# A change to a kernel

A Trainium2 kernel in Tile. Each change is traced through the code before it is run; then its result is given, and at the end why.

## The inputs

From the reference program:

~~~python
D_MODEL = 1024
BATCH = 1
SEQ = 256
DEPTH = 2
HEAD_DIM = 64
DIL_PATTERNS = ((128, 1), (512, 4), (2048, 16))
DIL_HEADS = 4
N_DIL_SUB = DIL_HEADS * len(DIL_PATTERNS)
DIL_QKV = N_DIL_SUB * HEAD_DIM
DIL_OUT = DIL_HEADS * HEAD_DIM
DIL_BLOCK = 64
WIN_HALF = 128
WIN_BLOCK = 128
WIN_Q = D_MODEL
WIN_Q_HEADS = WIN_Q // HEAD_DIM
WIN_KV_HEADS = 4
WIN_KV = WIN_KV_HEADS * HEAD_DIM
N_BRANCH = 2
SPLITS = (DIL_QKV, 2 * DIL_QKV, 3 * DIL_QKV,
          3 * DIL_QKV + WIN_Q, 3 * DIL_QKV + WIN_Q + WIN_KV, 3 * DIL_QKV + WIN_Q + 2 * WIN_KV)
IN_COLS = 3 * DIL_QKV + WIN_Q + 2 * WIN_KV + N_BRANCH * D_MODEL
N_EXPERTS = 16
CAPACITY_FACTOR = 2
D_EXPERT = 1024
RMS_EPS = 1e-6
NEG_INF = -1e30
DEPTH_2 = 1
CTX_LEN = 256
GRID_W = 64
EPS = 1e-6
HG_HEADS = 4
HG_DK = 128
HG_DV = 128
HG_KDIM = HG_HEADS * HG_DK
HG_WIDTH = HG_HEADS * HG_DV
CHUNK = 32
HY_WIDTH = 512
HY_SHORT = 3
HY_EMB = 33
HY_FILTER_HIDDEN = 64
HY_FILTER_SCALE = 0.05
HY_DECAY_TARGET = 1e-2
N_GROUPS = 4
def setup_inputs(seed=0):
    out = dict(first_inputs(seed))
    for name, value in second_inputs(seed + 1).items():
        if name != "x":
            out[name + "_2"] = value
    return out
def setup_inputs(seed=0):
    import zlib
    import numpy as np
    out = dict(_drawn_inputs(seed))
    spreads = {}
    factors = {'norm_mix': 3.988,
     'b_gate': 3.061,
     'sink_logit': 21.448,
     'norm_final': 3.023,
     'ctx_2': 7.644,
     'c_ctx_2': 8.0,
     'ada_b_2': 3.36,
     'norm1_g_2': 4.618,
     'norm2_g_2': 3.179,
     'hgrn_lb_2': 7.467,
     'hgrn_norm_g_2': 8.0,
     'hy_conv_b_2': 8.0,
     'hy_filt_b1_2': 6.34,
     'hy_filt_freq1_2': 8.0,
     'hy_filt_b2_2': 5.881,
     'hy_filt_freq2_2': 8.0,
     'hy_d_2': 2.736,
     'moe_router_g_b_2': 21.634,
     'moe_router_e_b_2': 38.272}
    for name, (base, spread) in spreads.items():
        noise = np.random.default_rng([zlib.crc32(name.encode()), seed]).standard_normal(out[name].shape)
        drawn = base * np.exp(spread * noise) if base else spread * noise
        out[name] = __import__('jax').numpy.asarray(drawn.astype(out[name].dtype))
    for name, factor in factors.items():
        out[name] = (out[name] * factor).astype(out[name].dtype)
    return out
~~~

## The kernel

This version passes the check below. Parts that the changes do not touch are left out, as marked.

~~~python
from contextlib import ExitStack, nullcontext
from itertools import islice
import numpy as np
import concourse.bass as bass
import concourse.tile as tile
from concourse import mybir
F = mybir.dt.float32
FR = mybir.dt.float32r
I32 = mybir.dt.int32
AF = mybir.ActivationFunctionType
OP = mybir.AluOpType
AX = mybir.AxisListType
PSUM = bass.MemoryType.PSUM
T, D = 256, 1024
KD = D // 128
L = 2
NE, CAP = 16, 32
EPS = 1e-6
PW = 2048
BIG = -1e33
HG = 4
NG, EG, CAP2 = 4, 8, 32
NE2 = NG * EG
FE = 512
TWO_PI = (6.28125, 0.00193500518798828125, 3.01991598196e-07)
MAGIC = 12582912.0
class Core:
    def __init__(self, ctx, tc, A):
        self.tc, self.nc, self.A = tc, tc.nc, A
        self.const = ctx.enter_context(tc.tile_pool(name="const", bufs=1))
        self.sb = ctx.enter_context(tc.tile_pool(name="sb", bufs=1))
        self.ps = ctx.enter_context(tc.tile_pool(name="ps", bufs=1, space=PSUM))
        self.flip = self.nsplit = self.nchunk = 0
        self.after = nullcontext
        self.idle, self.pre = (), []
    def load(self, name, shape, dt=F):
        t = self.const.tile(shape, dt, name=name)
        self.nc.sync.dma_start(out=t, in_=self.A[name])
        return t
    def chunk(self, src, parts=1):
        t = self.sb.tile([128, PW], F, name="w", tag="W", bufs=PLACES)
        n = src.shape[1] // parts
        for i in range(parts):
            self.sent = self.nc.sync.dma_start(out=t[:, i * n:(i + 1) * n], in_=src[:, i * n:(i + 1) * n])
        return t
    def next_chunk(self, src, parts=1):
        return self.pre.pop(0) if self.pre else self.chunk(src, parts)
    def fetch(self, out, src):
        with self.tc.issue_after(self.sent.ins):
            self.sent = self.nc.sync.dma_start(out=out, in_=self.A[src] if isinstance(src, str) else src)
    def bank(self, tag):
        return self.ps.tile([128, 512], F, name=tag, tag=tag, bufs=BANKS[tag])
    def t(self, shape, name, bufs=1, tag=None, dt=F):
        tag = tag or name
        if tag in WHOLE:
            tag, bufs = "W", PLACES
        return self.sb.tile(shape, dt, name=name, tag=tag, bufs=bufs)
    def copy(self, out, in_, scale=None, eng=None):
        if eng is None:
            eng = self.flip
            self.flip ^= 1
        if eng:
            if scale is None:
                self.nc.scalar.activation(out, in_, AF.Copy)
            else:
                self.nc.scalar.activation(out, in_, AF.Identity, scale=scale)
        elif scale is None:
            self.nc.vector.tensor_copy(out, in_)
        else:
            self.nc.vector.tensor_scalar(out, in_, scale, None, op0=OP.mult)
    def split(self, src):
        nc, n = self.nc, self.nsplit
        self.nsplit += 1
        hi = self.t([128, 512], "wh", 3, dt=FR)
        lo = self.t([128, 512], "wl", 3, dt=FR)
        self.hi = nc.scalar.activation(hi, src, AF.Copy)
        (nc.gpsimd if n in self.idle or n % 4 == 3 else nc.vector).tensor_tensor(lo, src, hi.bitcast(F), OP.subtract)
        return hi, lo
    def split_to(self, hi, lo, src, scale=None):
        nc = self.nc
        if scale is None:
            nc.scalar.activation(hi, src, AF.Copy)
            nc.vector.tensor_tensor(lo, src, hi.bitcast(F), OP.subtract)
        else:
            nc.scalar.activation(hi, src, AF.Identity, scale=scale)
            nc.vector.scalar_tensor_tensor(lo, src, scale, hi.bitcast(F), op0=OP.mult, op1=OP.subtract)
    def turn(self):
        return self.tc.issue_after(self.hi.ins)
    def mm3(self, out, l, r, start, stop):
        mm = self.nc.tensor.matmul
        mm(out, lhsT=l[0], rhs=r[0], start=start, stop=False)
        mm(out, lhsT=l[0], rhs=r[1], start=False, stop=False)
        mm(out, lhsT=l[1], rhs=r[0], start=False, stop=stop)
    def col_blocks(self, *args):
        for _ in self.col_steps(*args):
            pass
    def col_steps(self, w, nk, x, emit, b0=0):
        p = None
        for g in range(w.shape[1] // 512):
# ... lines 100 to 108 left out
            yield
    def row_blocks(self, *args):
        for _ in self.row_steps(*args):
            pass
    def row_steps(self, ws, x, emit, tag):
        p = [self.bank(tag), self.bank(tag)]
        k, nk = 0, sum(w.shape[1] for w in ws) // 512
# ... lines 116 to 123 left out
        for tt in range(2):
            emit(tt, p[tt])
    def rstd(self, src, n=D, dve=True, tag="P"):
        nc = self.nc
        ss = self.t([128, 2, 2], "ss", 2)
# ... lines 129 to 141 left out
        return r
    def normed(self, src):
        hn = self.t([128, 2, D], "hn")
        rs = self.rstd(src)
        self.nc.vector.tensor_scalar(hn[:, 0, :], src[:, 0, :], rs[:, 0:1], None, op0=OP.mult)
        self.nc.scalar.activation(hn[:, 1, :], src[:, 1, :], AF.Identity, scale=rs[:, 1:2])
        return hn
    def transposed(self, hn, emit, kbs=range(0, KD, 2), banks=("tp",)):
        for kb in kbs:
            p = self.bank(banks[kb // 2 % len(banks)])
            for j in range(2):
                for tt in range(2):
                    self.nc.tensor.transpose(p[:, j * 256 + tt * 128:j * 256 + tt * 128 + 128],
                                             hn[:, tt, (kb + j) * 128:(kb + j + 1) * 128], self.ident)
            for j in range(2):
                emit(kb + j, p[:, j * 256:(j + 1) * 256])
    def pair(self, name):
        return [self.t([128, KD, T], name + i, tag="hT" + i, dt=FR) for i in "ab"]
class Quarters:
    shape = (128, PW)
    def __init__(self, tiles):
        self.tiles = tiles
    def __getitem__(self, at):
        i, o = divmod(at[1].start, 512)
        return self.tiles[i][:, o:o + at[1].stop - at[1].start]
class Ahead:
    def __init__(self, K, h):
        self.K, self.h = K, h
        self.steps = self.run()
    def start(self):
        K = self.K
        self.x = K.pair("hT")
        self.qk = [K.t([128, 8, T], n) for n in ("qa", "qb")]
        self.V = K.t([128, 2, 1024], "V")
        self.Ga, self.Gb = K.t([128, 8, T], "Ga", tag="G"), K.t([128, 8, T], "Gb", tag="hgw")
        self.raw = K.t([128, 8, T], "raw", tag="x")
    def dest(self, j):
        for t, n, o in ((self.qk[0], 4, 0), (self.qk[1], 2, 0), (self.raw, 4, 0), (self.qk[1], 1, 4), (self.Ga, 4, 0), (self.Gb, 4, 0)):
            if j < n:
                return t[:, o + 2 * j:o + 2 * j + 2, :]
            j -= n
    def turned(self, q):
        K, x = self.K, self.x
        K.transposed(self.h, lambda kb, p: K.split_to(x[0][:, kb, :], x[1][:, kb, :], p, K.gmix[:, 1, kb:kb + 1]),
                     (2 * q,))
    def keep(self, q, to, p):
        if q == 0:
            self.K.copy(to, p)
        else:
            self.K.nc.vector.tensor_add(to, p, to)
    def pairs(self, q, c, done=None):
        K, x = self.K, self.x
# ... lines 194 to 207 left out
    def rows(self, q, done=None):
        K, x = self.K, self.x
        w = K.chunk(K.A["wk"][q, 4])
        for c in range(2):
            s = [K.split(w[:, (2 * kk + c) * 512:(2 * kk + c + 1) * 512]) for kk in range(2)]
            for tt in range(2):
                p = K.bank("mm")
                sl = slice(tt * 128, (tt + 1) * 128)
                for kk in range(2):
                    K.mm3(p, (x[0][:, 2 * q + kk, sl], x[1][:, 2 * q + kk, sl]), s[kk], kk == 0, kk == 1)
                to = self.V[:, tt, c * 512:(c + 1) * 512]
                self.keep(q, to, p)
                if done:
                    done(tt, to)
                yield
    def run(self):
        for q in range(3):
            if q == 0:
                self.start()
            self.turned(q)
            for c in range(5):
                yield from self.pairs(q, c)
            yield from self.rows(q)
HEAD = ((1, 3), (0, 3))
WHOLE = {"x", "hTa", "hTb", "qa", "qb", "qc", "V", "G", "hgw", "hn", "ob"}
PLACES = 21
NP = 4
SMALL = {"P": NP, "PT": NP, "wh": 3, "wl": 3, "oa": 2}
BANKS = {"mm": 2, "sc": 2, "tp": 2, "acc": 2}
SLOPE_A = [2.0 ** (-8.0 * (i + 1) / 12) for i in range(12)]
SLOPE_B = [2.0 ** (-8.0 * (i + 1) / 16) for i in range(16)]
def natural(ap):
    return ap.rearrange("p (c b a) -> p a b c", a=4, b=4)
def permuted(ap):
    return ap.rearrange("p (a b c) -> p a b c", a=4, b=4)
def weave(*streams):
    streams = [[g, n, 0.0] for g, n in streams]
    while streams:
        s = min(streams, key=lambda s: s[2])
        if next(s[0], StopIteration) is StopIteration:
            streams.remove(s)
        s[2] += 1.0 / s[1]
def mixer(K, h, l, ada, first=None, ahead=None):
    nc, A = K.nc, K.A
    if ahead:
        x = ahead.x
        ahead.turned(3)
    else:
        w_in = iter(A["w_in"])
        K.idle = range(K.nsplit + HEAD[l][0], K.nsplit + HEAD[l][1])
        x = K.pair("hT")
        K.transposed(h, lambda kb, p: K.split_to(x[0][:, kb, :], x[1][:, kb, :], p, K.gmix[:, l, kb:kb + 1]),
# ... lines 260 to 267 left out
    R = qk[1][:, 6, :]
# ... lines 269 to 273 left out
    else:
        V = K.t([128, 2, 1024], "V")
        Ga, Gb = K.t([128, 8, T], "Ga", tag="G"), K.t([128, 8, T], "Gb", tag="hgw")
    oa = [K.t([128, 2, T], f"oa{i}", 2, tag="oa", dt=FR) for i in range(2)]
    def emit_qd(b, p):
        if b < 6:
            nc.vector.scalar_tensor_tensor(qd[b], p, K.qsc[:, b:b + 1], R, op0=OP.mult, op1=OP.mult)
        else:
            nc.vector.tensor_mul(qd[b], p, R)
# ... lines 283 to 344 left out
    def ttr(P, s, neg, slope, init, m):
        nc.vector.tensor_tensor_reduce(P, s, neg, slope, init, OP.add, OP.max, m)
    def dilated():
        for pair in range(2):
            po = pos[pair]
            for tt in range(2):
                q = slice(tt * 128, tt * 128 + 128)
                PTs = []
                for half in range(2):
# ... lines 354 to 359 left out
                    P = K.t([128, 512], "P", NP)
                    m = K.t([128, 4], "m", 3)
                    ttr(P[:, :256], p[:, :256], K.negd[:, 512 + tt * 256:768 + tt * 256], SLOPE_A[s], -1e30, m[:, 0:1])
                    ttr(P[:, 256:384], p[:, 256:384], K.negd[:, 1024:1152], SLOPE_A[4 + s], m[:, 0:1], m[:, 1:2])
                    ttr(P[:, 384:], p[:, 384:], K.negd[:, 1152:1280], SLOPE_A[8 + s], m[:, 1:2], m[:, 2:3])
                    soften(P.unsqueeze(1), 1, m[:, 2:3])
                    pt = K.bank("tp")
                    for j in range(4):
                        nc.tensor.transpose(pt[:, j * 128:(j + 1) * 128], P[:, j * 128:(j + 1) * 128], K.ident)
                    PT = K.t([128, 512], "PT", NP)
                    K.copy(PT, pt)
                    PTs.append(PT)
                    yield
                for j, (g, kt) in enumerate(((0, 0), (0, 1), (1, tt), (2, tt))):
                    for half in range(2):
                        c = (4 * g + 2 * pair + half) * 64
                        nc.tensor.matmul(po[half * 64:half * 64 + 64, q], lhsT=V[:, kt, c:c + 64],
                                         rhs=PTs[half][:, j * 128:(j + 1) * 128], start=(j == 0), stop=(j == 3))
            K.split_to(oa[0][:, pair, :], oa[1][:, pair, :], po)
    ob = (K.t([128, 8, T], "ob0", tag="hn", dt=FR), K.t([128, 8, T], "ob1", tag="ob", dt=FR))
    def window():
        for pair in range(8):
            po = pos[pair % 2]
            PTs = []
            for half in range(2):
                kv = pair // 4 * 2 + half
                hd = 4 * kv + pair % 4
                hq = slice(half * 64, half * 64 + 64)
                p = K.bank("sc")
                P = K.t([128, 512], "P", NP)
                m = K.t([128, 4], "m", 3)
                sk = K.sink[:, l, hd:hd + 1].to_broadcast([128, 2])
                for tt in range(2):
                    sl = slice(tt * 256, (tt + 1) * 256)
                    q = QS[half][:, pair, tt * 128:(tt + 1) * 128]
                    nc.tensor.matmul(p[:, sl], lhsT=q, rhs=KK[:, half, kv // 2, :], start=True, stop=False)
                    nc.tensor.matmul(p[:, sl], lhsT=q[hq], rhs=KL[hq, kv // 2, :], start=False, stop=True)
                    ttr(P[:, sl], p[:, sl], K.negd[:, sl], SLOPE_B[hd], sk[:, tt:tt + 1], m[:, tt:tt + 1])
                soften(P.rearrange("p (t k) -> p t k", t=2), 2, m[:, :2], sk)
                pt = K.bank("tp")
                for kt in range(2):
                    for tt in range(2):
                        nc.tensor.transpose(pt[:, kt * 256 + tt * 128:kt * 256 + tt * 128 + 128],
                                            P[:, tt * 256 + kt * 128:tt * 256 + kt * 128 + 128], K.ident)
                PT = K.t([128, 512], "PT", NP)
                K.copy(PT, pt)
                PTs.append(PT)
                yield
            for kt in range(2):
                for half in range(2):
                    c = 768 + (pair // 4 * 2 + half) * 64
                    nc.tensor.matmul(po[half * 64:half * 64 + 64, :T], lhsT=V[:, kt, c:c + 64],
                                     rhs=PTs[half][:, kt * 256:(kt + 1) * 256], start=(kt == 0), stop=(kt == 1))
            K.split_to(ob[0][:, pair, :], ob[1][:, pair, :], po)
    def project_w():
        if ahead:
            yield from late[1]
            yield from islice(late2, 3)
            return
        for c in range(5):
            K.col_blocks(K.chunk(next(w_in)), KD, x, emit_qw, 2 * c)
            yield
    def gates():
        if ahead:
            yield from late2
            yield from ahead.pairs(3, 3, done)
            yield from ahead.pairs(3, 4, done)
            return
        for c in range(8):
            def emit(b, p):
                nc.vector.tensor_mul((Ga if b < 8 else Gb)[:, b % 8, :], p, R)
            K.col_blocks(K.chunk(next(w_in)), KD, x, emit, 2 * c)
            yield
    QS = [K.t([128, 8, T], "q0", tag="qc", dt=FR), K.t([128, 8, T], "q1", tag="x", dt=FR)]
    kx = K.t([128, 8, T], "kx", tag="x", dt=FR)
    KK, KL = kx[:, 0:4, :].rearrange("p (x j) t -> p x j t", x=2), kx[:, 4:6, :]
    pos = K.bank("acc").rearrange("p (i t) -> p i t", i=2)
    pos = [pos[:, i] for i in range(2)]
    late2 = ahead and ahead.pairs(3, 2, done)
    weave((project_w(), 5), (dilated(), 8))
    weave((gates(), 8), (islice(ada, 5), 5), (window(), 20))
    def opened(G, b, p, i):
        with K.tc.issue_after(last[-1].ins), K.turn():
            nc.scalar.activation(G[:, b, :], G[:, b, :], AF.Sigmoid, bias=K.bgate[:, l, i + b:i + b + 1])
        nc.vector.tensor_mul(G[:, b, :], p, G[:, b, :])
    K.col_blocks(K.chunk(A["w_a"][l]), 2, oa, lambda b, p: opened(Ga, b, p, 0))
    mT = K.pair("mT")
    def merge(b, p):
        opened(Gb, b, p, 8)
        nc.gpsimd.tensor_add(Ga[:, b, :], Ga[:, b, :], Gb[:, b, :])
        K.split_to(mT[0][:, b, :], mT[1][:, b, :], Ga[:, b, :])
    for c in range(4):
        K.col_blocks(K.chunk(A["w_b"][l, c]), KD, ob, merge, 2 * c)
    for c in range(2):
        def add(tt, p):
            hs = h[:, tt, c * 512:(c + 1) * 512]
            nc.vector.tensor_add(hs, p, hs)
        K.row_blocks([K.chunk(A["w_o"][l, 2 * c + i]) for i in range(2)], mT, add, ("sc", "mm")[c])
        yield
def ada(K, rd):
    nc = K.nc
    p = K.bank("acc")
    for k in range(KD):
        w = K.chunk(K.A["ada"][rd, k])
        with K.after():
            for j in range(4):
                nc.tensor.matmul(p[32 * j:32 * j + 32, :], lhsT=K.cs32[:, k, :],
                                 rhs=w[:, j * 512:(j + 1) * 512], start=(k == 0), stop=(k == KD - 1),
                                 tile_position=(0, 32 * j))
        yield
    ms = K.t([128, 512], "ms", NP, tag="PT")
    nc.vector.tensor_copy(ms, p)
    q = K.bank("tp")
    for b in range(4):
        nc.tensor.transpose(q[:, b * 128:(b + 1) * 128], ms[:, b * 128:(b + 1) * 128], K.ident)
    qv = q.rearrange("p (b j r) -> p j b r", b=4, j=4)
    for j in range(4):
        o = 16 * rd + 4 * j
        nc.vector.tensor_tensor(K.mod[:, o:o + 4, :], qv[:, j, :, 0:2],
                                K.adab[:, o:o + 4].unsqueeze(2).to_broadcast([128, 4, 2]), OP.add)
    if rd == 0:
        nc.vector.tensor_scalar(K.A1, K.mod[:, 8:16, :], 1.0, None, op0=OP.add)
        nc.vector.tensor_tensor(K.A1, K.A1, K.g12[:, 0, :].unsqueeze(2).to_broadcast([128, KD, 2]), OP.mult)
    else:
        nc.vector.scalar_tensor_tensor(K.A2, K.mod[:, 24:32, 0], 1.0, K.g12[:, 1, :], op0=OP.add, op1=OP.mult)
    yield
def ada_gate(K, g):
    nc = K.nc
    p = K.bank("acc")
    for c in range(4):
        w = K.chunk(K.A["ada"][2, 4 * g + c])
        with K.after():
            for j in range(4):
                nc.tensor.matmul(p[32 * j:32 * j + 32, :], lhsT=K.cs32[:, 2 * c + j // 2, :],
                                 rhs=w[:, j * 512:(j + 1) * 512], start=(c == 0), stop=(c == 3),
                                 tile_position=(0, 32 * j))
    gb = K.t([128, 512], "gb", NP, tag="P")
    K.fetch(gb, K.A["gtb"][g])
    K.ms = K.t([128, 512], "ms", tag="wr")
    nc.vector.tensor_add(K.ms, p, gb)
def spread_gate(K, g):
    nc = K.nc
    if g == 0:
        K.gt = K.t([128, PW], "gt", tag="x").rearrange("p (a b) -> p a b", a=2)
    for c in range(2):
        q = K.bank("tp")
        sel = K.t([128, 128], "sel", 2, tag="Ge")
        nc.vector.memset(sel, 0.0)
        for i in (c, 2 + c):
            nc.vector.memset(sel[32 * i:32 * i + 1, :], 1.0)
        nc.tensor.matmul(q, lhsT=sel, rhs=K.ms, start=True, stop=True)
        K.copy(K.gt[:, g, c * 512:(c + 1) * 512], q)
def first_loads(K):
    nc, A = K.nc, K.A
    K.negd = K.t([128, 1280], "negd", tag="cA")
    nc.sync.dma_start(out=K.negd, in_=A["negd"])
    K.sink, K.bgate = K.load("sink", [128, L, 16]), K.load("bgate", [128, L, 16])
    K.gffn = K.load("gffn", [128, L, KD])
    K.wr = K.t([128, L, KD, 32], "wr")
    nc.sync.dma_start(out=K.wr, in_=A["wr"])
    K.iota, K.fold = K.load("iota", [128, CAP2 + 1]), K.load("fold", [128, 96])
    ada_setup(K)
    K.hgn, K.cw, K.hyd = K.load("hgn", [128, 1]), K.load("cw", [128, 4, 12]), K.load("hyd", [128, 4])
    K.br2 = K.load("br2", [128, 36])
def ada_setup(K):
    nc = K.nc
    cv = K.load("cv", [128, KD, 2])
    K.adab = K.load("adab", [128, 32])
    K.g12 = K.load("g12", [128, 2, KD])
    cs = K.const.tile([128, KD, 2], F, name="cs")
    nc.scalar.activation(cs, cv, AF.Silu)
    K.cs32 = K.t([128, KD, 32], "cs32")
    nc.vector.tensor_copy(K.cs32.rearrange("p k (r v) -> p k r v", v=2), cs.unsqueeze(2).to_broadcast([128, KD, 16, 2]))
    K.mod = K.const.tile([128, 32, 2], F, name="mod")
    K.A1 = K.const.tile([128, KD, 2], F, name="A1")
    K.A2 = K.const.tile([128, KD], F, name="A2")
    K.B1, K.B2 = K.mod[:, 0:8, :], K.mod[:, 16:24, 0]
def route(K, h, wr, ne, gain):
    nc = K.nc
    hT = K.t([128, KD, T], "hTr", tag="hn")
    w = 128 // ne
    n = KD // w
# ... lines 542 to 553 left out
        K.routed = nc.tensor.matmul(q[:, tt * ne:(tt + 1) * ne], lhsT=lT[:, tt * 128:(tt + 1) * 128],
                         rhs=K.fold[:, :ne] if ne == 32 else K.fold[:, 32:], start=True, stop=True)
    K.logits = q
    yield
def scaled_tokens(K, h, rs, t, behind):
    for c in range(2):
        sl = slice(c * 512, (c + 1) * 512)
        for tt in range(2):
            with K.tc.issue_after(behind.ins):
                K.nc.scalar.activation(t[:, tt, sl], h[:, tt, sl], AF.Identity, scale=rs[:, tt:tt + 1])
    return t
def experts(K, h, l, mix, ada, prep, ahead=None):
    nc, A = K.nc, K.A
# ... lines 567 to 587 left out
        sent = nc.tensor.transpose(p[:NE, tt * 128:(tt + 1) * 128], aff[:, tt, :], K.ident)
    K.after = lambda: K.tc.issue_after(sent.ins)
    tk = [K.t([128, 512], "tk", 2, tag="oa") for _ in range(2)]
    affN, wk, wk2, pre = (t[:NE, i * T:(i + 1) * T] for t in tk for i in range(2))
# ... lines 592 to 603 left out
    hn = scaled_tokens(K, h, rs, K.t([128, 2, D], "ht2", tag="hTb"), ex)
# ... lines 605 to 621 left out
    nc.vector.tensor_copy(st.rearrange("p a b -> p (a b)"), p[:, :2 * NE])
    K.after = nullcontext
    ohs, xTs = [], []
    def gather(g):
        oh = K.t([128, 2, 8, CAP], "oh", 2, tag="oa")
        for tt in range(2):
            nc.vector.tensor_tensor(oh[:, tt], st[:, tt, 8 * g:8 * g + 8].unsqueeze(2).to_broadcast([128, 8, CAP]),
                                    K.iota[:, 1:CAP + 1].unsqueeze(1).to_broadcast([128, 8, CAP]), OP.is_equal)
        xT = K.t([128, KD, T], "xT", tag="qa" if g else "hTa")
        ohs.append(oh)
        xTs.append(xT)
        return gather_x(K, xT, hn, oh, K.gffn[:, l])
    ga = gather(0)
    own = ("hn", "ob") if ahead else ("G", "V")
    ws = [K.chunk(A["w_eg"][l, i // KD, i % KD]) for i in range(PLACES - 2)]
    hid, Ge = [], []
    gw = K.t([128, 4], "gw4")
    for e in range(NE):
        if e == 2:
            for _ in gather(1):
                pass
        oh, xT = ohs[e // 8], xTs[e // 8]
        gu = K.bank("mm")
        for k in range(KD):
            if e >= 4 and k % 3 == 2:
                next(prep, None)
            next(ga, None)
            w = ws.pop(0) if ws else K.chunk(A["w_eg"][l, e, k])
            for j in range(4):
                nc.tensor.matmul(gu[32 * j:32 * j + 32, :], lhsT=xT[:, k, (e % 8) * CAP:(e % 8 + 1) * CAP],
# ... lines 652 to 656 left out
        if e % 8 == 0:
            hid.append(K.t([128, 8, 4, 64], "hid", tag=own[e // 8]))
        gs = K.t([128, 512], "gs", NP, tag="P")
        K.copy(gs, gu)
# ... lines 661 to 667 left out
        if e % 8 == 7:
            p, q = K.bank("tp"), K.bank("acc")
            for y in range(2):
# ... lines 671 to 677 left out
                for x in range(4):
                    nc.vector.tensor_copy(gw[32 * x:32 * x + 32, e // 8 * 2 + y:e // 8 * 2 + y + 1],
                                          q[32 * x:32 * x + 32, 4 * y + x:4 * y + x + 1])
            Ge.append(K.t([128, 2, T], "Ge4", 2, tag="oa", dt=FR))
            K.copy(Ge[-1].rearrange("p a b -> p (a b)"), p)
    def add(q, y, yd):
        p = K.bank("sc")
        for tt in range(2):
            for i in range(2):
                nc.tensor.matmul(p[:, tt * T:(tt + 1) * T], lhsT=Ge[y // 2][:, y % 2, tt * 128:(tt + 1) * 128],
                                 rhs=yd[:, i], start=(i == 0), stop=(i == 1))
        hs = h[:, :, q * T:(q + 1) * T]
        nc.vector.tensor_add(hs, p.rearrange("p (t c) -> p t c", t=2), hs)
    late = None
    for q in range(4):
        for y in range(NE // 4):
            ws = [K.chunk(A["w_ed"][l, q, 4 * y + x]) for x in range(4)]
            dn = K.bank("acc")
            for fb in range(8):
                for x in range(4):
                    e = 4 * y + x
                    hh, f = divmod(fb, 4)
                    nc.tensor.matmul(dn[32 * x:32 * x + 32, :T], lhsT=hid[e // 8][:, e % 8, f, hh * 32:hh * 32 + 32],
                                     rhs=ws[x][:, fb * T:(fb + 1) * T], start=(fb == 0), stop=(fb == 7),
                                     tile_position=(0, 32 * x))
            if late:
                add(*late)
            yd = K.t([128, 2, T], "yd", NP, tag="PT", dt=FR)
            K.split_to(yd[:, 0], yd[:, 1], dn[:, :T], gw[:, y:y + 1])
            late = (q, y, yd)
            if ahead and q:
                for _ in islice(ahead.steps, (6, 6, 6, 5)[y]):
                    pass
                add(*late)
                late = None
            elif not ahead:
                next(prep, None)
    if late:
        add(*late)
def gather_x(K, xT, hn, oh, gain, bias=None):
    nc = K.nc
    for kb in range(KD):
        p = K.bank("sc")
        for tt in range(2):
            nc.tensor.matmul(p[:, :T], lhsT=hn[:, tt, kb * 128:(kb + 1) * 128],
                             rhs=oh[:, tt].rearrange("p a b -> p (a b)"), start=(tt == 0), stop=(tt == 1))
        if bias is None:
            K.copy(xT[:, kb, :], p[:, :T], gain[:, kb:kb + 1])
        else:
            nc.scalar.activation(xT[:, kb, :], p[:, :T], AF.Identity, bias=bias[:, kb:kb + 1], scale=gain[:, kb:kb + 1])
        yield
def prep(K):
    yield from long_filter(K)
    yield from context(K)
def context(K):
    nc, A = K.nc, K.A
    lbp = K.load("lbp", [128, 2, 8])
    lb = K.const.tile([128, 8], F, name="lb")
    oml = K.const.tile([128, 8], F, name="oml")
    mx = K.const.tile([128, 8], F, name="lbm")
    ex = K.const.tile([128, 2, 8], F, name="lbe")
# ... lines 739 to 745 left out
    K.lb, K.oml = lb, oml
# ... lines 747 to 756 left out
    K.S0 = s0[:, :1024].rearrange("p (d h v) -> p d h v", d=2, h=HG)
    K.row = s0[:, 1024:]
    vc = K.t([128, 2, 512], "vc", tag="hTb")
    ws = [K.chunk(A["w2v"][c]) for c in range(2)]
# ... lines 761 to 803 left out
    nc, A = K.nc, K.A
# ... lines 805 to 809 left out
    def sine(p, nb):
        a = K.t([128, 512], "P", NP)
        n = K.t([128, 512], "PT", NP)
        a, n, n2 = a[:64, :T], n[:64, :T], n[:64, T:]
        nc.vector.tensor_scalar(a, p, fr[:, nb:nb + 1], fr[:, nb + 1:nb + 2], op0=OP.add, op1=OP.mult)
        nc.vector.tensor_scalar(n, a, 0.15915494309189535, MAGIC, op0=OP.mult, op1=OP.add)
        nc.vector.tensor_scalar(n2, n, MAGIC, None, op0=OP.subtract)
        for c in TWO_PI:
            nc.vector.scalar_tensor_tensor(a, n2, -c, a, op0=OP.mult, op1=OP.add)
        nc.vector.tensor_scalar(a, a, 3.1415925, -3.1415925, op0=OP.min, op1=OP.max)
        nc.scalar.activation(a, a, AF.Sin)
        return a
# ... lines 822 to 830 left out
    dec, hs = K.t([128, 4, 512], "dec", tag="hgw"), K.t([128, 4, 512], "hs", tag="x")
# ... lines 832 to 844 left out
    K.KS = K.t([128, 2, 2, 512], "KS", tag="ob")
# ... lines 846 to 853 left out
def token_mixer(K, h):
    nc, A, tc = K.nc, K.A, K.tc
    sc = K.t([128, 2, D], "sincos", tag="V")
    K.fetch(sc, "sincos")
    gf = K.t([128, D], "gf", tag="qc")
# ... lines 859 to 865 left out
    hn = K.normed(h)
    x = K.pair("hT")
    def emit_h(kb, p):
        t = K.t([128, T], "ht", NP, tag="PT")
        nc.scalar.activation(natural(t), permuted(p), AF.Identity, bias=K.B1[:, kb, 0:1], scale=K.A1[:, kb, 0:1])
        nc.vector.tensor_copy(x[0][:, kb, :], t)
        nc.vector.tensor_tensor(x[1][:, kb, :], t, x[0][:, kb, :].bitcast(F), OP.subtract)
    K.transposed(hn, emit_h)
    cb = K.t([128, 5, 256], "cb", tag="cA")
    K.small = cb[:, 4]
    K.tri, K.rmask, K.bmask = cb[:, 0], cb[:, 1:3], cb[:, 3].bitcast(I32).rearrange("p (d t) -> p d t", d=2)
# ... lines 877 to 887 left out
    def emit_z(b, p):
        d, hd = divmod(b, 4)
        nc.scalar.activation(k_[d][:, hd, :], p, AF.Sigmoid, scale=-1.0)
        last.append(nc.scalar.activation(b_[d][:, hd, :], p, AF.Sigmoid))
    def project(*parts):
        for name, n, emit in parts:
            for c in range(n):
                yield from K.col_steps(K.chunk(A[name][c]), KD, x, emit, 2 * c)
    def project_qv():
        yield from project(("w2q", 2, lambda b, p: nc.vector.tensor_copy(q_[:, b, :], p)))
        yield from K.row_steps([K.chunk(A["w2v"][c]) for c in range(2)], x,
                               lambda tt, p: nc.vector.tensor_copy(v[:, tt, :], p), "sc")
# ... lines 900 to 920 left out
    def emit_hy(b, p):
        u = hy[b // 4][:, b % 4, :]
        nc.scalar.activation(u, p, AF.Identity, scale=K.cw[:, 1, b:b + 1], bias=K.cw[:, 3, b:b + 1])
        nc.vector.scalar_tensor_tensor(u[:, 1:], p[:, :T - 1], K.cw[:, 0, b:b + 1], u[:, 1:], op0=OP.mult, op1=OP.add)
        nc.vector.scalar_tensor_tensor(u[:, :T - 1], p[:, 1:], K.cw[:, 2, b:b + 1], u[:, :T - 1],
                                       op0=OP.mult, op1=OP.add)
        if b // 4 == 1:
            nc.gpsimd.tensor_mul(hy[0][:, b % 4, :], hy[0][:, b % 4, :], u)
    def hyena():
# ... lines 930 to 942 left out
        Y = K.t([128, 2, 2, 512], "Y", tag="hn")
        for ft in range(2):
            U = []
# ... lines 946 to 972 left out
        K.yb = y
    oo = [K.bank("acc"), K.bank("acc")]
    def hgrn():
# ... lines 976 to 1028 left out
        S = [K.S0[:, d].rearrange("p a b -> p (a b)") for d in range(2)]
# ... lines 1030 to 1083 left out
    def both():
        yield from hyena()
        yield from hgrn_out()
# ... lines 1087 to 1092 left out
    def opened(G, b, p):
        if b % 2 == 0:
            with tc.issue_after(last[-1].ins), K.turn():
                nc.scalar.activation(G[:, b:b + 2, :], G[:, b:b + 2, :], AF.Sigmoid)
        nc.vector.tensor_mul(G[:, b, :], p, G[:, b, :])
    for c in range(2):
        K.col_blocks(K.chunk(A["w2a"][c]), 4, ya, lambda b, p: opened(Ga, b, p), 4 * c)
    spread_gate(K, 0)
    mT = K.pair("mT")
    def merge(b, p):
        opened(Gb, b, p)
        t = K.t([128, T], "mt", NP, tag="P")
        nc.gpsimd.tensor_tensor(permuted(t), natural(Ga[:, b, :]), natural(Gb[:, b, :]), OP.add)
        K.split_to(mT[0][:, b, :], mT[1][:, b, :], t)
    for c in range(2):
        K.col_blocks(K.chunk(A["w2b"][c]), 4, yb, merge, 4 * c)
    for c in range(2):
        def add(tt, p):
            t1 = K.t([128, 512], "P", NP)
            nc.vector.tensor_mul(t1, p, K.gt[:, 0, c * 512:(c + 1) * 512])
            hs = h[:, tt, c * 512:(c + 1) * 512]
            (nc.vector if tt else nc.gpsimd).tensor_add(hs, hs, t1)
        ws = [K.chunk(A["w2o"][c, i]) for i in range(2)]
        if c == 0:
            K.wr = K.t([128, KD, 64], "wr2", tag="wr")
            K.fetch(K.wr, "wr2")
        K.row_blocks(ws, mT, add, ("sc", "mm")[c])
        yield
def moe(K, h, mix):
    nc, A, tc = K.nc, K.A, K.tc
    next(mix)
    br = K.t([128, 64], "brs")
    p = K.bank("tp")
    for k in range(KD):
        bb = K.t([128, 128], "bb", 2, tag="Ge")
        nc.vector.tensor_copy(bb, K.B2[:, k:k + 1].to_broadcast([128, 128]))
        nc.tensor.matmul(p[:, :64], lhsT=bb, rhs=K.wr[:, k, :], start=(k == 0), stop=(k == KD - 1))
    nc.vector.tensor_add(br[:, :36], p[:, :36], K.br2)
    rt = route(K, h, K.wr, 64, K.A2)
    next(rt)
    next(rt)
    for _ in mix:
        next(rt)
    q = K.logits
    rs = K.rstd(h, dve=False, tag="oa")
    K.after = lambda: tc.issue_after(K.routed.ins)
    ada_gate(K, 1)
    K.after = nullcontext
    R = K.t([128, 3, 2, NE2], "rt", tag="cs32")
    cmb, msk, slot = R[:, 0], R[:, 1], R[:, 2]
# ... lines 1143 to 1148 left out
    pre, eq, el, m8, s1, s2 = s[:, :, 4:8], s[:, :, 8:12], s[:, :, 16:24], s[:, :, 24:32], s[:, :, 32:40], s[:, :, 40:48]
    def over(a, n):
        return a.unsqueeze(2).to_broadcast([128, 2, n])
# ... lines 1152 to 1158 left out
    nc.vector.scalar_tensor_tensor(eq, pre, 1.0, eq, op0=OP.is_equal, op1=OP.mult)
# ... lines 1160 to 1186 left out
    nc.vector.tensor_reduce(pg, pre, axis=AX.X, op=OP.add)
# ... lines 1188 to 1196 left out
    nc.vector.tensor_tensor(s2, s2, over(den, EG), OP.mult)
    nc.vector.tensor_tensor(cmb.rearrange("p t (g e) -> p t g e", g=NG),
                            s2.unsqueeze(2).to_broadcast([128, 2, NG, EG]), eb, OP.mult)
    hs = [K.t([128, 2, D], f"ht{i}", tag=n, dt=FR) for i, n in enumerate(("hTb", "hn"))]
    for tt in range(2):
        for c in range(2):
            sl = slice(c * 512, (c + 1) * 512)
            K.split_to(hs[0][:, tt, sl], hs[1][:, tt, sl], h[:, tt, sl], rs[:, tt:tt + 1])
    mi = K.t([128, 1], "mi", dt=I32)
    most = K.t([128, 1], "most")
    p = K.bank("tp")
    nc.tensor.matmul(p[:, 0:32], lhsT=K.tri[:, 128:], rhs=msk[:, 0], start=True, stop=False)
    nc.tensor.matmul(p[:, 0:32], lhsT=K.tri[:, 128:], rhs=msk[:, 1], start=False, stop=True)
    nc.vector.tensor_reduce(most, p[:, 0:32], axis=AX.X, op=OP.max)
    nc.vector.tensor_copy(mi, most)
    K.pre = [K.chunk(A["w2eg"][2 * i + x, c]) for i in range(2) for c in range(4) for x in range(2)]
    K.pre.append(K.chunk(A["w2ed"][0, 0]))
    K.gf = K.t([128, D], "gf2", tag="cA")
    K.fetch(K.gf, "gfin2")
    moe_round(K, h, hs, cmb, slot, spread_gate)
    n = nc.values_load(mi[0:1, 0:1], min_val=0, max_val=T)
    with tc.If(n > CAP2):
        with tc.For_i(0, T // CAP2 - 1, 1):
            nc.vector.tensor_scalar(slot, slot, -float(CAP2), None, op0=OP.add)
            moe_round(K, h, hs, cmb, slot)
def moe_round(K, h, hn, cmb, slot, gate=None):
    nc, A = K.nc, K.A
    for q in range(NE2 // 8):
        oh = K.t([128, 2, 8, CAP2], "oh", 2, tag="oa", dt=FR)
        for tt in range(2):
            nc.vector.tensor_tensor(oh[:, tt], slot[:, tt, 8 * q:8 * q + 8].unsqueeze(2).to_broadcast([128, 8, CAP2]),
                                    K.iota[:, 1:CAP2 + 1].unsqueeze(1).to_broadcast([128, 8, CAP2]), OP.is_equal)
        xT = K.t([128, KD, T], "xT", tag="hTa")
        for kb in range(KD):
            p = K.bank("sc")
            for n, (part_, tt) in enumerate(((0, 0), (0, 1), (1, 0), (1, 1))):
                nc.tensor.matmul(p[:, :T], lhsT=hn[part_][:, tt, kb * 128:(kb + 1) * 128],
                                 rhs=oh[:, tt].rearrange("p a b -> p (a b)"), start=(n == 0), stop=(n == 3))
            if kb % 2:
                nc.scalar.activation(xT[:, kb, :], p[:, :T], AF.Identity, bias=K.B2[:, kb:kb + 1], scale=K.A2[:, kb:kb + 1])
            else:
                nc.vector.tensor_scalar(xT[:, kb, :], p[:, :T], K.A2[:, kb:kb + 1], K.B2[:, kb:kb + 1],
                                        op0=OP.mult, op1=OP.add)
        for i in (0, 4):
            moe_quad(K, h, xT, oh, cmb, 8 * q + i, i, gate)
            gate = None
def moe_quad(K, h, xT, oh, cmb, e, i, gate):
    nc, A = K.nc, K.A
    hid = []
# ... lines 1246 to 1286 left out
    for hf in range(2):
# ... lines 1288 to 1299 left out
        for tt in range(2):
            p = K.bank("sc")
            for n, part_ in enumerate((hi, lo)):
                nc.tensor.matmul(p, lhsT=Ge[:, tt * 128:(tt + 1) * 128], rhs=part_, start=(n == 0), stop=(n == 1))
            hs = h[:, tt, sl]
            nc.vector.tensor_add(hs, p, hs)
def final(K, h, out):
    nc = K.nc
    y = K.t([128, 2, D], "y", tag="hn")
    rs = K.rstd(h)
    for tt in range(2):
        for c in range(2):
            sl = slice(c * 512, (c + 1) * 512)
            nc.vector.scalar_tensor_tensor(y[:, tt, sl], h[:, tt, sl], rs[:, tt:tt + 1], K.gf[:, sl], op0=OP.mult, op1=OP.mult)
            nc.sync.dma_start(out=out[:, tt, sl], in_=y[:, tt, sl])
def body(tc, A, out, dbg=None):
    with ExitStack() as ctx:
        K = Core(ctx, tc, A)
        nc = K.nc
        dbg = dbg or (lambda *a: None)
        h = K.const.tile([128, 2, D], F, name="h")
        K.gmix, K.ident = K.load("gmix", [128, L, KD]), K.load("ident", [128, 128])
        first = []
        for c in range(2):
            sl = slice(c * 512, (c + 1) * 512)
            nc.scalar.dma_start(out=h[:, :, sl], in_=A["x"][:, :, sl])
            for i in range(2 * c, 2 * c + 2):
                t = K.t([128, 512], "w4", NP, tag="PT")
                nc.sync.dma_start(out=t, in_=A["w_in"][0, :, i * 512:(i + 1) * 512])
                first.append(t)
        K.qsc = K.load("qsc", [128, 14])
        K.mhalf = K.const.tile([128, 2], F, name="mhalf")
        nc.vector.memset(K.mhalf, -0.5)
        K.one = K.const.tile([128, 1], F, name="one")
        nc.vector.memset(K.one, 1.0)
        mod = ada(K, 0)
        ahead = Ahead(K, h)
        experts(K, h, 0, mixer(K, h, 0, mod, Quarters(first)), mod, iter(()), ahead)
        mod, pr = ada(K, 1), prep(K)
        experts(K, h, 1, mixer(K, h, 1, mod, ahead=ahead), mod, pr)
        for _ in pr:
            pass
# ... lines 1342 to 1345 left out
QORDER = [4 * (2 * (b // 4) + half) + b % 4 for b in range(8) for half in range(2)]
PERM = np.array([(p // 64) + 4 * ((p // 16) % 4) + 16 * (p % 16) for p in range(T)])
NATURAL = np.argsort(PERM)
def part(a):
    return np.moveaxis(a.reshape(a.shape[0] // 128, 128, *a.shape[1:]), 1, 0)
def cols(a):
    k, n = a.shape[0] // 128, a.shape[1] // 128
    return a.reshape(k, 128, n, 128).transpose(2, 1, 0, 3).reshape(n, 128, k * 128)
def pieces(a):
    n, _, x = a.shape
    if x <= PW:
        m = PW // x
        return a.reshape(n // m, m, 128, x).transpose(0, 2, 1, 3).reshape(n // m, 128, PW)
    return a.reshape(n, 128, x // PW, PW).transpose(0, 2, 1, 3).reshape(-1, 128, PW)
def rows(a):
    k, n = a.shape[0] // 128, a.shape[1] // 512
    return a.reshape(k // 4, 4, 128, n, 512).transpose(3, 0, 2, 1, 4).reshape(-1, 128, PW)
def constants():
# ... lines 1364 to 1368 left out
    def masked(ok):
        return np.where(ok, -d, f(BIG)).astype(f)
# ... lines 1371 to 1379 left out
    r, col = np.repeat(np.arange(4), 64), np.tile(np.arange(64), 4)
    om = (1.0 / (10000.0 ** (np.arange(256, dtype=f) / f(256)))).astype(f)
    def axis(pos):
        a = (pos[:, None].astype(f) * om[None]).astype(f)
        return np.concatenate([np.sin(a), np.cos(a)], axis=1)
    o["sincos"] = part(np.concatenate([axis(r), axis(col)], axis=1).astype(f)[PERM])
    o["tri"] = np.concatenate([s[:, None] < s[None, :], np.ones((128, 128))], axis=1).astype(f)
    same = s[:, None] // 32 == s[None, :] // 32
# ... lines 1388 to 1430 left out
    wr = i["w_router"].reshape(L, KD, 128, NE).transpose(2, 0, 1, 3)
# ... lines 1432 to 1450 left out
    wr = np.concatenate([i["moe_router_g_w_2"][0], we, np.zeros((D, 28), np.float32)], axis=1)
# ... lines 1452 to 1470 left out
def kernel(**inputs):
# ... lines 1472 to 1477 left out
    A = {k[3:]: nc.dram_tensor(k, a.shape, mybir.dt.from_np(a.dtype), kind="ExternalInput").ap()
         for k, a in arrays.items()}
    out = nc.dram_tensor("out_y", (128, 2, D), F, kind="ExternalOutput").ap()
# ... lines 1481 to 1486 left out
~~~

## The check

Each version is built for the chip and then run in the instruction-level simulator with its race detector on. The run must end, and the outputs must be finite and agree with the reference within bounds. A version can fail by a data race, a semaphore race, a deadlock, NaN or inf, wrong values, a read of memory that it has not written, or a refusal by the build. The simulator fills memory that was never written with NaN and refuses most reads of bytes that still belong to an earlier tile. Tile gives a tile its slot at its first write; tiles of one tag take their slots in the order in which the code first writes them, while other ready work may be reordered; a deadlock over slots is found when the kernel is built. The race detector takes semaphore waits and drains, with what follows from them, as order. Queue order serves between TensorE's matmuls and transposes, except in the row-tile case below; on another engine it does not order a compute instruction's write after an earlier compute instruction's read, whatever the distance. It also counts as data races, when nothing orders them, two engines on one PSUM bank and 32-partition quadrant, reads included; two matmuls from different row tiles of one tiling mode into one bank and quadrant; and two Pool instructions in which different Q7 cores both read or both write the same 16 partitions, the cores being counted from each operand's start partition. A wait on an engine's compute instruction covers its earlier compute instructions. Most reads of SBUF or PSUM bytes last written under another tensor's name are refused, padding included.

## Change 1, to the kernel above

~~~diff
--- before.py
+++ after.py
@@ -1,5 +1,5 @@
 from contextlib import ExitStack, nullcontext
-from itertools import islice
+from itertools import cycle, islice
 import numpy as np
 import concourse.bass as bass
 import concourse.tile as tile
@@ -32,28 +32,32 @@
         self.ps = ctx.enter_context(tc.tile_pool(name="ps", bufs=1, space=PSUM))
         self.flip = self.nsplit = self.nchunk = 0
         self.after = nullcontext
-        self.idle, self.pre = (), []
+        self.idle, self.pre, self.sent = (), [], None
+        self.use("W")
     def load(self, name, shape, dt=F):
         t = self.const.tile(shape, dt, name=name)
-        self.nc.sync.dma_start(out=t, in_=self.A[name])
+        self.fetch(t, name)
         return t
+    def use(self, places):
+        self.ring = cycle(places)
+    def fetch(self, out, src):
+        with self.tc.issue_after(self.sent.ins) if self.sent else nullcontext():
+            self.sent = self.nc.sync.dma_start(out=out, in_=self.A[src] if isinstance(src, str) else src)
     def chunk(self, src, parts=1):
-        t = self.sb.tile([128, PW], F, name="w", tag="W", bufs=PLACES)
+        tag = next(self.ring)
+        t = self.sb.tile([128, PW], F, name="w", tag=tag, bufs=PLACES[tag])
         n = src.shape[1] // parts
         for i in range(parts):
-            self.sent = self.nc.sync.dma_start(out=t[:, i * n:(i + 1) * n], in_=src[:, i * n:(i + 1) * n])
+            self.fetch(t[:, i * n:(i + 1) * n], src[:, i * n:(i + 1) * n])
         return t
     def next_chunk(self, src, parts=1):
         return self.pre.pop(0) if self.pre else self.chunk(src, parts)
-    def fetch(self, out, src):
-        with self.tc.issue_after(self.sent.ins):
-            self.sent = self.nc.sync.dma_start(out=out, in_=self.A[src] if isinstance(src, str) else src)
     def bank(self, tag):
         return self.ps.tile([128, 512], F, name=tag, tag=tag, bufs=BANKS[tag])
     def t(self, shape, name, bufs=1, tag=None, dt=F):
         tag = tag or name
         if tag in WHOLE:
-            tag, bufs = "W", PLACES
+            tag, bufs = "T", PLACES["T"]
         return self.sb.tile(shape, dt, name=name, tag=tag, bufs=bufs)
     def copy(self, out, in_, scale=None, eng=None):
         if eng is None:
@@ -230,7 +234,9 @@
             yield from self.rows(q)
 HEAD = ((1, 3), (0, 3))
 WHOLE = {"x", "hTa", "hTb", "qa", "qb", "qc", "V", "G", "hgw", "hn", "ob"}
-PLACES = 21
+ROOM2 = "TWWTTTTWWTTTWWWWT"
+ROOM, FEW = "TWWWWTTTTTTWWTTTWWW", "WWWWTWWWWWT"
+PLACES = {"W": 9, "T": 12}
 NP = 4
 SMALL = {"P": NP, "PT": NP, "wh": 3, "wl": 3, "oa": 2}
 BANKS = {"mm": 2, "sc": 2, "tp": 2, "acc": 2}
@@ -376,7 +382,7 @@
                         nc.tensor.matmul(po[half * 64:half * 64 + 64, q], lhsT=V[:, kt, c:c + 64],
                                          rhs=PTs[half][:, j * 128:(j + 1) * 128], start=(j == 0), stop=(j == 3))
             K.split_to(oa[0][:, pair, :], oa[1][:, pair, :], po)
-    ob = (K.t([128, 8, T], "ob0", tag="hn", dt=FR), K.t([128, 8, T], "ob1", tag="ob", dt=FR))
+    ob = []
     def window():
         for pair in range(8):
             po = pos[pair % 2]
@@ -410,6 +416,8 @@
                     c = 768 + (pair // 4 * 2 + half) * 64
                     nc.tensor.matmul(po[half * 64:half * 64 + 64, :T], lhsT=V[:, kt, c:c + 64],
                                      rhs=PTs[half][:, kt * 256:(kt + 1) * 256], start=(kt == 0), stop=(kt == 1))
+            if not ob:
+                ob.extend(K.t([128, 8, T], f"ob{i}", tag="ob", dt=FR) for i in range(2))
             K.split_to(ob[0][:, pair, :], ob[1][:, pair, :], po)
     def project_w():
         if ahead:
@@ -454,6 +462,7 @@
         def add(tt, p):
             hs = h[:, tt, c * 512:(c + 1) * 512]
             nc.vector.tensor_add(hs, p, hs)
+        K.use("W" if c else "T")
         K.row_blocks([K.chunk(A["w_o"][l, 2 * c + i]) for i in range(2)], mT, add, ("sc", "mm")[c])
         yield
 def ada(K, rd):
@@ -512,11 +521,11 @@
 def first_loads(K):
     nc, A = K.nc, K.A
     K.negd = K.t([128, 1280], "negd", tag="cA")
-    nc.sync.dma_start(out=K.negd, in_=A["negd"])
+    K.fetch(K.negd, "negd")
     K.sink, K.bgate = K.load("sink", [128, L, 16]), K.load("bgate", [128, L, 16])
     K.gffn = K.load("gffn", [128, L, KD])
     K.wr = K.t([128, L, KD, 32], "wr")
-    nc.sync.dma_start(out=K.wr, in_=A["wr"])
+    K.fetch(K.wr, "wr")
     K.iota, K.fold = K.load("iota", [128, CAP2 + 1]), K.load("fold", [128, 96])
     ada_setup(K)
     K.hgn, K.cw, K.hyd = K.load("hgn", [128, 1]), K.load("cw", [128, 4, 12]), K.load("hyd", [128, 4])
@@ -633,7 +642,9 @@
         return gather_x(K, xT, hn, oh, K.gffn[:, l])
     ga = gather(0)
     own = ("hn", "ob") if ahead else ("G", "V")
-    ws = [K.chunk(A["w_eg"][l, i // KD, i % KD]) for i in range(PLACES - 2)]
+    K.use(ROOM)
+    ws = [K.chunk(A["w_eg"][l, i // KD, i % KD]) for i in range(len(ROOM))]
+    K.use("WT" if ahead else FEW)
     hid, Ge = [], []
     gw = K.t([128, 4], "gw4")
     for e in range(NE):
@@ -691,6 +702,8 @@
     late = None
     for q in range(4):
         for y in range(NE // 4):
+            if q == 1 and y == 0:
+                K.use(FEW)
             ws = [K.chunk(A["w_ed"][l, q, 4 * y + x]) for x in range(4)]
             dn = K.bank("acc")
             for fb in range(8):
@@ -714,6 +727,7 @@
                 next(prep, None)
     if late:
         add(*late)
+    K.use("W")
 def gather_x(K, xT, hn, oh, gain, bias=None):
     nc = K.nc
     for kb in range(KD):
@@ -1112,7 +1126,9 @@
             nc.vector.tensor_mul(t1, p, K.gt[:, 0, c * 512:(c + 1) * 512])
             hs = h[:, tt, c * 512:(c + 1) * 512]
             (nc.vector if tt else nc.gpsimd).tensor_add(hs, hs, t1)
+        K.use("W" if c else "T")
         ws = [K.chunk(A["w2o"][c, i]) for i in range(2)]
+        K.use("W")
         if c == 0:
             K.wr = K.t([128, KD, 64], "wr2", tag="wr")
             K.fetch(K.wr, "wr2")
@@ -1209,14 +1225,19 @@
     nc.tensor.matmul(p[:, 0:32], lhsT=K.tri[:, 128:], rhs=msk[:, 1], start=False, stop=True)
     nc.vector.tensor_reduce(most, p[:, 0:32], axis=AX.X, op=OP.max)
     nc.vector.tensor_copy(mi, most)
+    K.use(ROOM2)
     K.pre = [K.chunk(A["w2eg"][2 * i + x, c]) for i in range(2) for c in range(4) for x in range(2)]
     K.pre.append(K.chunk(A["w2ed"][0, 0]))
-    K.gf = K.t([128, D], "gf2", tag="cA")
-    K.fetch(K.gf, "gfin2")
-    moe_round(K, h, hs, cmb, slot, spread_gate)
+    K.use("WWTWT")
+    def gate(*args):
+        spread_gate(*args)
+        K.gf = K.t([128, D], "gf2", tag="cA")
+        K.fetch(K.gf, "gfin2")
+    moe_round(K, h, hs, cmb, slot, gate)
     n = nc.values_load(mi[0:1, 0:1], min_val=0, max_val=T)
     with tc.If(n > CAP2):
         with tc.For_i(0, T // CAP2 - 1, 1):
+            K.sent = None
             nc.vector.tensor_scalar(slot, slot, -float(CAP2), None, op0=OP.add)
             moe_round(K, h, hs, cmb, slot)
 def moe_round(K, h, hn, cmb, slot, gate=None):
@@ -1325,7 +1346,7 @@
             nc.scalar.dma_start(out=h[:, :, sl], in_=A["x"][:, :, sl])
             for i in range(2 * c, 2 * c + 2):
                 t = K.t([128, 512], "w4", NP, tag="PT")
-                nc.sync.dma_start(out=t, in_=A["w_in"][0, :, i * 512:(i + 1) * 512])
+                K.fetch(t, A["w_in"][0, :, i * 512:(i + 1) * 512])
                 first.append(t)
         K.qsc = K.load("qsc", [128, 14])
         K.mhalf = K.const.tile([128, 2], F, name="mhalf")
~~~

### Trace

1. The hunks, in the diff's order.
 - Import of `cycle`.
 - `Core`: `self.sent` starts as `None`; `use` sets a ring of tag letters; `load`, `chunk` and every constant go through `fetch`, which chains each sync-queue DMA behind the last.
 - `chunk` takes its tag from the ring. `t` sends `WHOLE` names to tag `T`.
 - Constants: `PLACES` goes from 21 to `{"W": 9, "T": 12}`; new strings `ROOM`, `FEW`, `ROOM2`.
 - `mixer`: `ob` is made lazily in `window`; `K.use("W" if c else "T")` before the `w_o` chunks.
 - `first_loads` and `body`: DMAs through `fetch`.
 - `experts`: ring `ROOM` for the first weights, then `"WT"` or `FEW`, then `FEW` at q=1, and `"W"` at the end.
 - `token_mixer`: `T` for the first two `w2o` chunks, then `W`.
 - `moe`: `ROOM2` for the 17 `K.pre` chunks, then `"WWTWT"`; the `gf2` load moves into a `gate` closure; `K.sent = None` in the loop.

2. Space. `W` and `T` tiles are at most 2048 fp32, 8 KiB: `[128, PW]`, `[128, 8, T]`, `[128, 2, D]`, `[128, 2, 2, 512]`. Before, 21 × 8 KiB; now (9 + 12) × 8 KiB. The total is the same. Closed.

3. `fetch`. The first caller is `K.load("gmix", ...)` with `self.sent` None, so `nullcontext()` is entered; later calls order DMA issue on the sync queue. All of `fetch`'s DMAs are issued from that queue, and the edge carries no data. Each tile's data order still comes from Tile's own dependencies. `src[:, ...]` is an access pattern, not a string, so the `isinstance` branch is right. In the loop `K.sent = None` keeps the first DMA of the body from being tied to an instruction outside it. Can `sent` from the loop leak out? `final` calls `nc.sync.dma_start` directly, so no.

4. Does `load` before `first_loads` change who writes the bytes? `negd` and `wr` are still written whole under their own names before their readers. Chaining in code order could deadlock only if a DMA waited for a slot that a later DMA must free. That reduces to the slot counts below.

5. `mixer`, l=0, tag `T`. At the first window write, the tiles possibly live are `x` pair (2), `qk` (2), `V`, `Ga`, `Gb`, `q0`, `q1`, `kx` = 10, plus `ob0`, `ob1` = 12. That fits 12. Lines 260 to 273 are partly left out; the count rests on printed names.

6. `mixer`, l=1. Live from `Ahead`: pair (2), `qa`, `qb`, `V`, `Ga`, `Gb`, `raw` = 8; with `q0`, `q1`, `kx` 11. `ob` would bring 13. Is anything released before it? `ob` is now first written after the `dilated()` weave and after the first window heads. `raw` holds window queries, by its `dest` place, and `QS` takes them over, and `qa` is used by the dilated part. The lazy `ob` is what gives these time to be released. `emit_qw` and `done` are left out, so this stays probable, not proved; it is not the deciding place.

7. `w_o` chunks at c=0 in `T`: `Ga`, `Gb`, `ob` (2), `mT` (2) and 2 chunks, 8 at most. At c=1 the ring is `W`. Closed.

8. `experts`. `ROOM = "TWWWWTTTTTTWWTTTWWW"`: runs T1 W4 T6 W2 T3 W3, so 10 T and 9 W, 19 in all, the old `PLACES - 2`. Besides these, live in `T` are `ht2` (tag `hTb`) and `xT` (tag `hTa`), both written from `gather(0)` on. `ga` is a generator, so is `xT` written only inside the e loop, after the chunks? `next(ga, None)` runs at each k, so yes. 10 + `ht2` + `xT` = 12 of 12, and 9 of 9 in `W`. `xT` gets the last slot, the matmuls of e=0 run, and chunks 0, 5, 6, 7 (all T) free four slots before `hid` and the second `xT`. No cycle.

9. Down projections with `ahead`: `Ahead` 8 tiles + `hid` 2 = 10, leaving 2 slots for the T chunks of `FEW` (2 in 11). Each group of four chunks is consumed before the next steps. Closes. At l=1 the tiles of `prep` are partly left out and no total can be formed.

10. `moe`. `ROOM2 = "TWWTTTTWWTTTWWWWT"`: runs T1 W2 T4 W2 T3 W4 T1. T = 1 + 4 + 3 + 1 = 9; W = 2 + 2 + 4 = 8; 17 letters for the 16 `w2eg` chunks and the one `w2ed` chunk. So chunk 16, `w2ed[0, 0]`, is in `T`.

11. What else holds `T` slots when these are written? `K.gt = K.t([128, PW], "gt", tag="x")`, made in `spread_gate(K, 0)`: `x` is in `WHOLE`, so `T`. `hs = [... ("hTb", "hn")]`: two more in `T`, written by `split_to` before `K.pre` in the code. That is 3. With 9 chunks, 12 of 12.

12. Is `K.gt` free by then? `spread_gate` makes a new tile only for `g == 0`; `ada_gate(K, 1)` has loaded the second gate, and `moe_round(..., gate)` calls `spread_gate(*args)` later to write `K.gt[:, g, ...]` in the same tile. The call's arguments sit in left-out lines of `moe_quad`, but `K.ms` from `ada_gate(K, 1)` has no other visible spreader. Release waits for all accessors, so `gt` stays held. `hs` is read by the gathers of all four q, so it is held too.

13. Now `moe_round`, q=0: `xT = K.t([128, KD, T], "xT", tag="hTa")` is also `T`. Its first write, `nc.vector.tensor_scalar(xT[:, kb, :], ...)` at kb=0, comes after all nine T chunks in code order, so it is the 13th holder of 12 slots. Which of the 12 can be released first? `gt`: needs the gate inside `moe_quad`. `hs`: needs gathers up to q=3. Chunks: `K.pre` is popped by `next_chunk` and its weights multiply gathered tokens in `moe_quad(K, h, xT, ...)`, so they need `xT`. All twelve wait on `xT`, and `xT` waits for one of them.

14. Cross-check with the passing constant: 17 chunks + `gt` + 2 `hs` + `xT` = 21 = old `PLACES`. It filled the common pool exactly. In the split, `W` uses 8 of 9 and one place stands idle while `T` needs 13 of 12. `experts`' 10 + 2 and 9 close exactly, so the two sums are counted the same way.

15. Could reordering save it? Tiles of one tag are first written in code order, so `xT` cannot overtake the `w2ed` chunk. Moving `gf2` to the gate touches tag `cA` only and frees no `T` place.

16. Weighing. The split keeps space and data order; the lazy `ob`, `ROOM` and `FEW` fit. `ROOM2` with `gt`, `hs` and `xT` wants 13 of 12 places in `T`, with every holder waiting on `xT`. That holds on every schedule and should be found when the kernel is built. The forecast is a slot deadlock.

Verdict before the run: it deadlocks (chance of passing: 6 in 100).

### Result

The version deadlocked.

~~~text
DeadlockException: Deadlock detected!
Tile sc_13572 (needed by I-13573, InstMatmult from kernel.py::1254) is waiting for a slot of tag 'sc' (without tag= or offset=, a tile's tag is its name) of pool 'ps' (bufs=2); all of that tag's slots are held by sc_13560, sc_13566.
Tile xT_13559 (needed by I-13565, InstTensorScalarPtr from kernel.py::1259) is waiting for a slot of tag 'T' of pool 'sb' (bufs=12); all of that tag's slots are held by gt_12964, ht0_13505, ht1_13506, w_13522, w_13528, w_13530, w_13532, w_13534, w_13540, w_13542, w_13544, w_13554.
Tile oh_14450 (needed by I-14451, InstTensorTensor from kernel.py::1248) is waiting for a slot of tag 'oa' of pool 'sb' (bufs=2); all of that tag's slots are held by oh_13556, oh_13994.
Tile w_13723 (needed by I-13724, InstDMACopy from kernel.py::45) is waiting for a slot of tag 'W' of pool 'sb' (bufs=9); all of that tag's slots are held by w_13524, w_13526, w_13536, w_13538, w_13546, w_13548, w_13550, w_13552, w_13721.
If the tiles on a line above must be live at the same time, raise bufs= for their tag or give some of them another tag.
  line 1502, in kernel: with tile.TileContext(nc, schedule_with_timeline_sim=True) as tc:
~~~

## Trying a fix

Step 13 found it: xT_13559 waits for tag T (bufs=12), held by gt_12964, ht0_13505, ht1_13506 and nine w tiles, w_13522 to w_13554. A repair must move one prefetched chunk to W, which has its ninth place free; the last letter of ROOM2 suffices.

~~~diff
--- before.py
+++ after.py
@@ -235,5 +235,5 @@
 HEAD = ((1, 3), (0, 3))
 WHOLE = {"x", "hTa", "hTb", "qa", "qb", "qc", "V", "G", "hgw", "hn", "ob"}
-ROOM2 = "TWWTTTTWWTTTWWWWT"
+ROOM2 = "TWWTTTTWWTTTWWWWW"
 ROOM, FEW = "TWWWWTTTTTTWWTTTWWW", "WWWWTWWWWWT"
 PLACES = {"W": 9, "T": 12}
~~~

T then holds 8 chunks, gt and two ht tiles, so xT is the twelfth of 12; W holds 9 of 9, and the space is unchanged. The first quad can consume its chunks and free W places for the ring WWTWT. The remaining risk is a left-out line of moe_quad that keeps more W chunks live at once, or a race hidden so far; both look unlikely. Chance of passing: 90 in 100.

The patched version passed the check.

The run confirms that one `T` place fewer lets the version pass, though it was not run on a chip. The patch cures the fault and keeps the split; it gives up the spare `W` place at the prefetch. The try's "must move one prefetched chunk to W" is too strong: prefetching one `T` chunk fewer would also leave `xT` a place. Another `T` letter of `ROOM2` could likely change instead. The forecast's remark on `moe_quad` was a guess at left-out lines.

## Why change 1 failed

Tiles of one tag take slots in the code's order of first writes, so a prefetched tile of that tag must not take the slot that its own consumers' next tile needs. The rule comes from the check. Before the change one pool of 21 places held the chunks and the other tiles together, with no wall between `W` and `T`, and the same set filled it exactly.

On a chip. The build stops while the instructions are being ordered, so no program exists and nothing reaches a chip.

The trace in hindsight. The verdict was right, and the cause was the real one. Step 13 decided it, on the counts of steps 10 and 11. Step 14's "`W` uses 8 of 9" holds for the prefetch; the ninth `W` holder in the message is a later chunk.

Two statements are false. The first is in step 8: it has `ht2` and `xT` both written from `gather(0)` on, but `scaled_tokens` writes `ht2` before that call, and `xT` is first written in the e loop. The count of 12 is not touched by it. The second is in step 6, which says that the lazy `ob` gives the earlier tiles time to be released. Tile gives a slot at the first write, and in both versions the first write of each `ob` tile is the `K.split_to` at the end of the first pair in `window`, so moving the `K.t` calls there does not delay the slots.

Steps 12 and 13 lean on `moe_quad`, partly left out, for the gate call and the use of the weights; the message confirms that `gt` and the nine chunks were still held. Steps 5, 6 and 9 rested on left-out lines; step 6's doubt over 13 tiles in `mixer` is settled for this check by the patched version, which keeps the lazy `ob` and passed.

To carry over. When one shared tag is split into two, recount each new tag at every prefetch: tiles already held, the prefetched tiles that take that tag, and the next tile their consumers need, since a total that just fitted the common pool can overfill one part while the other has a free place.
